# A change to a kernel

A Trainium2 kernel in raw Bass. Each change is traced through the code before it is run; then its result is given, and at the end why.

## The inputs

From the reference program:

~~~python
D_MODEL = 1024
BATCH = 1
SEQ = 256
DEPTH = 1
GRID_W = 64
CTX_LEN = 256
N_Q_HEADS = 8
N_KV_HEADS = 2
HEAD_DIM = 64
GROUP = N_Q_HEADS // N_KV_HEADS
ATTN_DIM = N_Q_HEADS * HEAD_DIM
KV_DIM = N_KV_HEADS * HEAD_DIM
CONV_DIM = D_MODEL - ATTN_DIM
MIX_DIM = ATTN_DIM + CONV_DIM
CONV_K = 3
OFF_K = ATTN_DIM
OFF_V = OFF_K + KV_DIM
OFF_B = OFF_V + KV_DIM
OFF_C = OFF_B + CONV_DIM
OFF_U = OFF_C + CONV_DIM
MIX_IN_DIM = OFF_U + CONV_DIM
D_FF = 2816
N_MOD = 9
ROPE_THETA = 10000.0
Q_BLOCK = 128
ATTN_SCALE = HEAD_DIM ** -0.5
EPS = 1e-6
A_GROUPS = 4
A_GROUP_DIM = 128
A_WIDTH = A_GROUPS * A_GROUP_DIM
CHUNK = 128
N_HEADS = 4
HEAD_DIM_2 = 128
B_WIDTH = N_HEADS * HEAD_DIM_2
KV_LATENT = 256
ROT_DIM = HEAD_DIM_2 // 4
IDX_HEADS = 4
IDX_DIM = 64
IDX_ROT = IDX_DIM // 4
TOPK_MAX = 256
ROPE_THETA_2 = 500000.0
N_BRANCHES = 2
PEER_HEADS = 8
PEER_KEY_DIM = 256
PEER_HALF = PEER_KEY_DIM // 2
N_KEYS = 128
N_EXPERTS = N_KEYS * N_KEYS
PEER_TOPK = 16
PEER_BLOCK = 128
def setup_inputs(seed=0):
    out = dict(first_inputs(seed))
    for name, value in second_inputs(seed + 1).items():
        if name != "x":
            out[name + "_2"] = value
    return out
def setup_inputs(seed=0):
    import zlib
    import numpy as np
    out = dict(_drawn_inputs(seed))
    spreads = {}
    factors = {'norm_ffn1': 3.909,
     'q_norm': 5.591,
     'k_norm': 5.942,
     'attn_out_norm': 3.184,
     'conv_out_norm': 3.26,
     'norm_ffn2': 3.898,
     'norm1_g_2': 2.845,
     'v_norm_g_2': 26.821,
     'v_norm_b_2': 25.757,
     'kv_norm_g_2': 8.0,
     'q_norm_g_2': 8.0,
     'k_norm_g_2': 8.0,
     'norm2_g_2': 37.784,
     'spatial_b_2': 3.754}
    for name, (base, spread) in spreads.items():
        noise = np.random.default_rng([zlib.crc32(name.encode()), seed]).standard_normal(out[name].shape)
        drawn = base * np.exp(spread * noise) if base else spread * noise
        out[name] = __import__('jax').numpy.asarray(drawn.astype(out[name].dtype))
    for name, factor in factors.items():
        out[name] = (out[name] * factor).astype(out[name].dtype)
    return out
~~~

## The kernel

This version passes the check below. Parts that the changes do not touch are left out, as marked.

~~~python
from contextlib import ExitStack
import numpy as np
import concourse.bass as bass
from concourse import mybir
F32 = mybir.dt.float32
U32 = mybir.dt.uint32
I32 = mybir.dt.int32
FR = mybir.dt.float32r
ALU = mybir.AluOpType
ACT = mybir.ActivationFunctionType
AX = mybir.AxisListType.X
EPS = 1e-6
BIG = 1e30
NS = 8
NSP = 4
AHEAD = 3
CV = {}
CVN = 0
for _n, _w in [("c2", 16), ("b_ada", 72), ("g_ffn1", 8), ("g_mix", 8), ("g_ffn2", 8), ("g_fin", 8),
               ("g_n1", 8), ("g_n2", 8), ("conv", 12), ("con", 4),
               ("kvn", 2), ("qn2", 1), ("kn2", 1)]:
    CV[_n] = (CVN, CVN + _w)
    CVN += _w
KC = {}
KCN = 0
for _n, _w in [("ident", 128), ("ones", 128), ("perm2", 128), ("perm3", 128), ("both", 128), ("perm4", 128),
               ("cosn", 128), ("sinn", 128), ("gqk", 256), ("cap", 512), ("iota", 16), ("inv2", 1), ("inv3", 1)]:
    KC[_n] = (KCN, KCN + _w)
# ... lines 29 to 35 left out
class Tally:
    def __init__(self, sem, step=1):
        self.sem, self.step, self.n, self.value, self.counted = sem, step, 0, {}, False
    def to(self, *name):
        self.n += 1
        self.value[name] = self.n * self.step
        return self.sem, self.step
    def also(self, *name):
        self.value[name] = self.n * self.step
    def at(self, *name):
        return self.sem, self.value[name] if self.counted else self.value.get(name, self.step)
# ... lines 47 to 51 left out
    def wait_ge(self, sem, value):
        if self.met.get(sem.name, 0) < value:
            self.met[sem.name] = value
            self.e.wait_ge(sem, value)
# ... lines 56 to 60 left out
class Banks:
    def __init__(self):
        self.of = {}
        self.restart()
    def restart(self):
        self.turn, self.held, self.use, self.i = list(range(6)), set(), {}, 0
    def order(self, turn):
        self.turn, self.i = list(turn), 0
    def take(self, key):
        while True:
            b = self.turn[self.i % len(self.turn)]
            self.i += 1
            if b not in self.held:
# ... lines 74 to 80 stand in the diff
GROUPS = (range(0, 3), range(3, 6), range(6, 8))
def outs(st_, rn):
    if (st_, rn) == ("f1", 1):
        return ([(d, 0, 512) for d in range(JOINT)] + [(d, 0, 256) for d in range(JOINT, 8)]
                + [(d, 256, 512) for d in range(JOINT, 8)])
    return [(d, 0, 512 if st_ == "f1" else 256) for d in range(8)]
def mix_order():
    out = [("proj", "q", c) for c in range(4)] + [("copy", "q"), ("proj", "kv", 0), ("rope", "q", 0), ("rope", "q", 1)]
# ... lines 89 to 158 left out
def peer_order(early, late):
# ... lines 160 to 169 left out
    def more():
        if work:
            out.append(work.pop(0))
            if out[-1][3] == 3:
                routed.add(out[-1][1:3])
# ... lines 175 to 180 left out
        times, before = use.get(n, (0, None))
        buf[t, k] = n, times + 1, before
        use[n] = times + 1, (t, k)
    for c in range(128):
        t, k0 = divmod(2 * c, 128)
        while (t, k0 // 16) not in routed:
            more()
        out.append(("gather", t, k0))
# ... lines 189 to 195 stand in the diff
    out.append(("finish", 1))
    return out, buf
def program(nc, T, out, dbg=None):
    ctx = ExitStack()
    with ctx:
# ... lines 201 to 204 left out
        mm, ac, dv, po = (Tally(sem(n)) for n in ("pe_group", "act_result", "dve_result", "pool_result"))
        s_hi, s_lo = sem("high_part"), sem("low_part")
        s_w = [sem(f"weights_in{i}") for i in range(NS)]
        s_a = [sem(f"ada_rows_in{i}") for i in range(3)]
        s_c, s_c2, s_c3, s_sb = (sem(n) for n in ("vectors_in", "gating_consts_in", "consts_in", "c_rows_in"))
        s_x = [sem("x_in0"), sem("x_in1")]
        s_uk, s_k, s_out, s_aon = sem("wuk_wuv_in"), sem("subkeys_in"), sem("out_stored"), sem("attn_out_gain_in")
        tallies = (mm, ac, dv, po)
        banks = Banks()
        psum = [ctx.enter_context(nc.psum_tensor(f"ps{i}", [128, 512], F32)) for i in range(8)]
        ring = sb("ring", [128, NS, 1024])
        with ExitStack() as once:
            WR, HR, AR = (once.enter_context(nc.sbuf_tensor(n, [128, w], FR))
                          for n, w in (("WR", 8192), ("HR", 8192), ("AR", 11264)))
        WF, HF, AA = (sb(n, [128, w]) for n, w in (("WF", 8192), ("HF", 8192), ("AF", 11264)))
        WS = WR[:, :].rearrange("p (s h c) -> p s h c", s=NSP, h=2)
        Hs = HR[:, :].rearrange("p (h k t) -> p h k t", h=2, k=8)
        XT = sb("XT", [128, 8, 512])
        AB = sb("AB", [128, 6144])
# ... lines 224 to 229 left out
        kc = sb("kc", [128, KCN])
        M = sb("M", [128, 72, 2])
# ... lines 232 to 239 left out
        def K(n):
            return kc[:, KC[n][0]:KC[n][1]]
        def Hp(k, a, b_):
            return Hs[:, 0, k, a:b_], Hs[:, 1, k, a:b_]
        def sq(a, b_):
            return sqf[:, 256 * a:256 * b_]
        def R(a, b_):
            return Rf[:, 256 * a:256 * b_]
        scv = sc2[:, :].rearrange("p (k s) -> p k s", k=8)
        sbc = AB[:, 0:2048].rearrange("p (s k) -> p s k", s=2)
        junk = AB[:, 2048:3072]
        BA = C("b_ada")
# ... lines 252 to 273 left out
        MXR = AR[:, 0:4096].rearrange("p (h k t) -> p h k t", h=2, k=8)
# ... lines 275 to 325 left out
        gate = AB[:, 4352:4608].rearrange("p (a b) -> p a b", a=2)
        av = AB[:, 4608:4864].rearrange("p (a b) -> p a b", a=2)
        D = AB[:, 4864:5888].rearrange("p (s c) -> p s c", s=8)
        at = [8192]
# ... lines 330 to 346 left out
        ijf = take(2, 16)
        oh = take(512)
        isel = take(2, 16)
# ... lines 350 to 358 stand in the diff
        def tile(src, nk, cols, *key):
            at_, parts = 0, []
            while at_ < nk:
                n = min(8, nk - at_)
                parts.append((len(W), at_, n))
                W.append((src[:, at_ * cols:(at_ + n) * cols], n, cols))
# ... lines 365 to 369 left out
                    tile(T[win][j], 8, 128, st_, "gate", j)
                    tile(T[win][22 + j], 8, 128, st_, "up", j)
# ... lines 372 to 375 left out
        ffn_tiles("f1", "f1i", "f1o", F1)
# ... lines 377 to 388 left out
        for s in SEC:
            if s[0] == "proj" and s[1] == "vA":
                tile(T["w2v"][s[2]], 2, 512, "vA", s[2])
            elif s[0] == "proj":
                src = T[s[1]][s[2]] if s[1] in ("wa", "wb") else T["w2"][base2[s[1]] + s[2]]
                tile(src, 8, 128, s[1], s[2])
        for d in range(8):
            tile(T["wo"][d], 8, 128, "wo", d)
        for s in PEER:
            if s[0] == "queries":
# ... lines 399 to 404 stand in the diff
        def halves(m):
            _, nk, cols = W[m]
            return [WS[:, m % NSP, h, 0:nk * cols].rearrange("p (k c) -> p k c", k=nk) for h in range(2)]
        def landed(r):
            return s_w[r % NS], 16 * (r // NS + 1)
        def emptied(key):
            t = ac if ("ps",) + key in ac.value else dv
# ... lines 412 to 420 stand in the diff
        def relu_of(i, p):
            return P2[:, p, :] if i else relu[:, p, :]
        def tensor_program(e):
            q = Once(e)
            banks.restart()
            def bank(*key):
                b, before = banks.take(key)
# ... lines 428 to 433 stand in the diff
                return e.matmul(o, l[1], r[0], start=False, stop=last)
            def project(key, rhs, N, ready):
                o = bank(*key)[:, 0:N]
                n = len(rhs)
                for m, k0, nk in TILES[key]:
                    q.wait_ge(s_lo, m + 1)
                    wh, wl = halves(m)
# ... lines 441 to 445 left out
                mm.also(*key)
            def total(key, N, lhs, part, summed, rest=None, rest_in=None):
                o = bank(*key)[:, 0:N]
                q.wait_ge(*summed)
                x = e.matmul(o, K(lhs), part, start=True, stop=rest is None)
                if rest is not None:
                    q.wait_ge(*rest_in)
# ... lines 453 to 472 stand in the diff
                    if st_ == "f2":
                        for ks in (range(0, 6), range(6, 8)):
                            for w in ("gate", "up"):
                                m = last_tile(st_, w, 0)
                                o = (bank(st_, w, 0) if ks[0] == 0 else bank_of(st_, w, 0))[:, 0:258]
                                q.wait_ge(s_lo, m + 1)
                                wh, wl = halves(m)
                                for k in ks:
                                    q.wait_ge(*dv.at("mo", "raw", k))
                                    x = three(o, (wh[:, k, :], wl[:, k, :]), (raw[0][:, k, :], raw[1][:, k, :]), k == 0, k == 7)
                                if ks[0]:
                                    x.then_inc(*mm.to("w", m))
                                    mm.also(st_, w, 0)
# ... lines 486 to 491 stand in the diff
                                project((st_, w, j), [(raw[0][:, k, :], raw[1][:, k, :]) for k in range(8)], 258,
                                        lambda k: dv.at("mo", "raw", k))
                    for d, a, z in outs(st_, rn):
                        project((st_, "out", rn, d, a), [(Ar[:, 0, k, a:z], Ar[:, 1, k, a:z]) for k in range(len(js))], z - a,
                                lambda k: dv.at(st_, "act", js[k]))
                        if (rn, d, a) == (1, JOINT, 256):
                            total(("rms", st_, 0), 256, "ones", sq(0, 1), po.at("sq", "f1x", 6), sq(2, 3), dv.at("sqlast", "f1x"))
            ffn("f1", 512, F1)
            banks.order(range(8))
            q.wait_ge(s_c3, 32)
            for s in MIX:
                if s[0] == "proj" and s[1] in ("q", "kv"):
                    _, w, c = s
                    nk, n = (2, 512) if w == "q" else (4, 256)
                    if c == 0:
                        for b in range(2):
                            bank(w, b)
                            banks.held.add(banks.of[w, b])
                    m = last_tile(w, c)
                    q.wait_ge(s_lo, m + 1)
                    wh, wl = halves(m)
# ... lines 513 to 576 left out
                elif s[0] == "out":
                    _, w, c = s
# ... lines 579 to 732 left out
            for ks in (range(0, 6), range(6, 8)):
                for d in range(2):
# ... lines 735 to 737 left out
                    wh, wl = halves(m)
# ... lines 739 to 748 left out
            for s in PEER:
# ... lines 750 to 761 left out
                elif s[0] == "route" and s[3] == 0:
                    _, t_, hd, _ = s
# ... lines 764 to 771 left out
                elif s[0] in ("turn_h", "turn_y"):
                    _, t_, h = s
                    o = bank(*s)
                    for k in range(4):
                        kk = 4 * h + k
                        q.wait_ge(*(ac.at("hf", kk) if s[0] == "turn_h" else dv.at("x2", kk)))
                        src = hF[:, kk, :] if s[0] == "turn_h" else xs[kk]
                        x = e.transpose(o[:, 128 * k:128 * k + 128], src[:, 128 * t_:128 * t_ + 128], K("ident"))
                    x.then_inc(*mm.to(*s))
                elif s[0] == "second":
                    _, t_, k0 = s
                    ab = 6 - 2 * t_
                    for k in (k0, k0 + 1):
                        n, times, _ = GB[t_, k]
                        if k == 0:
                            for b in (ab, ab + 1):
                                q.wait_ge(*emptied(banks.use[b]))
# ... lines 789 to 797 left out
        def scalar_program(e):
            q = Once(e)
            done = [0]
            def hi(upto):
                while done[0] < min(upto + 1, NW):
# ... lines 803 to 812 stand in the diff
                q.wait_ge(*mm.at(*key))
                e.copy(dst, src).then_inc(*ac.to("ps", *key))
                ac.also(*key)
# ... lines 816 to 818 left out
            def shifted(key, k, f, ns, sh):
                for s in range(ns):
                    a = slice(256 * s, 256 * s + 256)
                    q.wait_ge(*dv.at(key, "f", k, s))
                    e.activation(Hp(k, a.start, a.stop)[0], F[:, f, a], ACT.Identity, bias=sh[:, s:s + 1]).then_inc(
# ... lines 824 to 844 stand in the diff
                        hi_for(st_, "up", j)
                        if st_ == "f2":
                            q.wait_ge(*dv.at("shift", "gate", j))
                            e.activation(raw_gate(j), raw_gate(j), ACT.Silu, bias=raw_shift(j, 0)).then_inc(*ac.to("silu", j))
                            continue
                        q.wait_ge(*mm.at(st_, "gate", j))
                        if j >= 2:
                            q.wait_ge(*dv.at(st_, "act", j - 2))
                        e.activation(sg[:, j % 2, 0:N], bank_of(st_, "gate", j)[:, 0:N], ACT.Silu).then_inc(
# ... lines 854 to 858 left out
            def squares(key, k, src, ready, first, via):
# ... lines 860 to 864 left out
                e.activation(first if k == 0 else via[0](k), src, ACT.Square).then_inc(*ac.to("sq", key, k))
# ... lines 866 to 893 left out
            for s in MIX:
                if s[0] == "proj":
                    _, w, j = s
# ... lines 897 to 1079 left out
            for s in PEER:
# ... lines 1081 to 1087 left out
                elif s[0] == "route":
                    _, t_, hd, p = s
# ... lines 1090 to 1104 left out
                elif s[0] in ("turn_h", "turn_y"):
                    _, t_, h = s
                    if s[0] == "turn_y":
                        q.wait_ge(*mm.at("row", 0, NE - 1))
# ... lines 1109 to 1112 left out
                    else:
                        e.copy(yN[:, t_, 512 * h:512 * h + 512], bank_of(*s)[:, :]).then_inc(*ac.to("ps", *s))
                    ac.also(*s)
                elif s[0] == "second":
                    _, t_, k0 = s
                    for ks in alone(t_, k0):
                        w_ = av[:, t_, ks[0]:ks[-1] + 1]
                        q.wait_ge(*dv.at("dot", t_, ks[-1]))
                        e.activation(w_, w_, ACT.Gelu_apprx_tanh).then_inc(*ac.to("gelu", t_, ks[0]))
                        q.wait_ge(*dv.at("gate", t_, k0 // 16))
                        q.wait_ge(*ac.now())
                        for k in ks:
                            e.activation(av[:, t_, k:k + 1], av[:, t_, k:k + 1], ACT.Copy,
                                         scale=gate[:, t_, k:k + 1]).then_inc(*ac.to("weight", t_, k))
                        for k in ks:
                            if nd >= 8:
                                q.wait_ge(*mm.at("row", *divmod(nd - 8, 128)))
                            q.wait_ge(*ac.at("weight", t_, k))
                            e.activation(D[:, nd % 8, :], K("ident"), ACT.Copy, scale=av[:, t_, k:k + 1]).then_inc(
                                *ac.to("diag", t_, k))
# ... lines 1133 to 1146 stand in the diff
            def ada_row(i, src, n):
                for s in range(n):
                    o = src if s == n - 1 else junk
                    if o is junk and junked:
                        q.wait_ge(*junked[0])
                    e.tensor_tensor_reduce(o, src, sbc[:, s, :], 1.0, 0.0, ALU.mult, ALU.add,
                                           Mr[:, i, s:s + 1]).then_inc(*dv.to("ada row", i, s))
                    if o is junk:
                        junked[:] = [dv.now()]
            def ada_rows(n):
                for _ in range(n):
# ... lines 1158 to 1161 left out
                    which, j = divmod(i, 8)
# ... lines 1163 to 1165 left out
                    ada_row(i, AB[:, 3072 + 1024 * s_:4096 + 1024 * s_], n_)
                    dv.also("ada used", i)
                    if j == 7:
                        q.wait_ge(*dv.now())
                        e.tensor_tensor(M[:, 8 * which:8 * which + 8, 0:n_], Mr[:, 8 * which:8 * which + 8, 0:n_],
# ... lines 1171 to 1180 stand in the diff
                    q.wait_ge(*dv.now())
                    e.tensor_scalar(M[:, 8 * ch + j, :], Mr[:, 8 * ch + j, :], BA[:, 8 * ch + j:8 * ch + j + 1], None,
                                    ALU.add).then_inc(*dv.to("M", ch, j))
            def recip(key, r, N, inv, mul=None):
                q.wait_ge(*mm.at("rms", *key))
                src = bank_of("rms", *key)[:, 0:N]
                if mul is None:
                    e.tensor_scalar(r, src, inv, EPS, ALU.mult, ALU.add).then_inc(*dv.to("ps", "rms", *key))
                else:
                    q.wait_ge(*dv.now())
                    e.scalar_tensor_tensor(out=r, in0=src, scalar=inv, in1=mul, op0=ALU.mult, op1=ALU.mult).then_inc(
# ... lines 1192 to 1196 left out
            def last_square(key, src, dst, ready, scale=1.0):
                q.wait_ge(*ready)
                e.scalar_tensor_tensor(out=dst, in0=src, scalar=scale, in1=src, op0=ALU.mult, op1=ALU.mult).then_inc(
                    *dv.to("sqlast", key))
                if not isinstance(scale, float):
                    q.wait_ge(*dv.now())
                    e.tensor_scalar(dst, dst, scale, None, ALU.mult).then_inc(*dv.to("sqlast", key))
            def parts(dst, src, *name):
                e.tensor_copy(dst[0], src).then_inc(*dv.to(*name, "hi"))
                q.wait_ge(*dv.now())
                e.tensor_tensor(dst[1], src, dst[0].bitcast(F32), ALU.subtract).then_inc(*dv.to(*name))
            def low_shifted(key, k, f, ns, sh):
                for s in range(ns):
                    a = slice(256 * s, 256 * s + 256)
                    hi, low = Hp(k, a.start, a.stop)
                    q.wait_ge(*ac.at(key, "hi", k, s))
                    e.scalar_tensor_tensor(out=low, in0=F[:, f, a], scalar=sh[:, s:s + 1], in1=hi.bitcast(F32),
                                           op0=ALU.add, op1=ALU.subtract).then_inc(*dv.to(key, "h", k, s))
                dv.also(key, "h", k)
            def modulated(key, gain, ish, ns, r, free_f):
                while ("M", ish + 1) not in dv.value or ada[0] < 8 * ish + 16:
                    ada_rows(1)
                sh, scl = M[:, 8 * ish:8 * ish + 8, :], M[:, 8 * ish + 8:8 * ish + 16, :]
                q.wait_ge(*dv.at("M", ish + 1))
                e.scalar_tensor_tensor(out=co[:, :, 0:ns], in0=scl[:, :, 0:ns], scalar=1.0,
# ... lines 1222 to 1243 stand in the diff
                                       op1=ALU.mult).then_inc(*dv.to("f1", "co", j))
# ... lines 1245 to 1260 stand in the diff
                    Ar = AR[:, :].rearrange("p (h k t) -> p h k t", h=2, k=len(js))
                    for i, j in enumerate(js):
                        lo_for(st_, "gate", j)
                        if rows:
                            ada_rows(1 + (i % 2 == 0))
                        lo_for(st_, "up", j)
                        g_ = sg[:, j % 2, 0:N]
                        if st_ == "f2":
                            g_, u_ = raw_gate(j), raw_up(j)
                            og, ou = bank_of(st_, "gate", j), bank_of(st_, "up", j)
                            q.wait_ge(*mm.at(st_, "gate", j))
                            e.tensor_tensor(g_, og[:, 0:256], R(2, 3), ALU.mult).then_inc(*dv.to("gate", j))
                            e.tensor_copy(raw_shift(j, 0), og[:, 256:257]).then_inc(*dv.to("ps", st_, "gate", j))
                            dv.also("shift", "gate", j)
                            q.wait_ge(*mm.at(st_, "up", j))
                            e.tensor_tensor(u_, ou[:, 0:256], R(2, 3), ALU.mult).then_inc(*dv.to("up", j))
                            e.tensor_copy(raw_shift(j, 1), ou[:, 256:257]).then_inc(*dv.to("ps", st_, "up", j))
                            q.wait_ge(*dv.now())
                            q.wait_ge(*ac.at("silu", j))
# ... lines 1280 to 1286 left out
                        e.tensor_tensor(g_, g_, bank_of(st_, "up", j)[:, 0:N], ALU.mult).then_inc(
                            *dv.to("ps", st_, "up", j))
# ... lines 1289 to 1321 left out
                e.tensor_scalar(r, bank_of("rms", "f1", t_)[:, 0:256], 1.0 / 1024, EPS, ALU.mult, ALU.add).then_inc(
                    *dv.to("ps", "rms", "f1", t_))
# ... lines 1324 to 1332 left out
            def mix_low(t_, k):
                a = slice(256 * t_, 256 * t_ + 256)
                hi, low = Hp(k, a.start, a.stop)
# ... lines 1336 to 1370 left out
                e.tensor_tensor(tmp, src, sin, ALU.mult).then_inc(*dv.to("ps", "rope", *key))
# ... lines 1372 to 1594 left out
            e.tensor_scalar(ra, bank_of("rms", "f2")[:, 0:256], 1.0 / 1024, EPS, ALU.mult, ALU.add).then_inc(
                *dv.to("ps", "rms", "f2"))
# ... lines 1597 to 1600 left out
            e.scalar_tensor_tensor(out=rc, in0=bank_of("rms", "f2g")[:, 0:256], scalar=1.0 / 1024, in1=rc, op0=ALU.mult,
                                   op1=ALU.add).then_inc(*dv.to("ps", "rms", "f2g"))
# ... lines 1603 to 1696 left out
                    e.tensor_tensor(ki, o[:, 0:256], rt[:, 3, :], ALU.mult).then_inc(*dv.to("ps", "rope", w, j))
# ... lines 1698 to 1738 left out
                    e.tensor_scalar(rq, bank_of("rms", "q2")[:, 0:8], 128 * EPS, None, ALU.add).then_inc(
                        *dv.to("ps", "rms", "q2"))
# ... lines 1741 to 1882 left out
                    e.tensor_scalar(gg, gg, small[:, c + 2:c + 3], None, ALU.mult).then_inc(*dv.to("gate", t_, hd))
            for s in PEER:
# ... lines 1885 to 1891 left out
                elif s[0] == "dot":
                    _, t_, k0 = s
                    q.wait_ge(*ac.at("turn_h", t_, 1))
                    for k in (k0, k0 + 1):
                        n, times, _ = GB[t_, k]
# ... lines 1897 to 1909 left out
        def pool_program(e):
            q = Once(e)
            def add_squares(key, n, dst, via):
                for k in range(1, n):
                    q.wait_ge(*ac.at("sq", key, k))
# ... lines 1915 to 1924 stand in the diff
            add_squares("f1", JOINT, sq(0, 2), lambda k: sq(2, 4))
            for t_, key in enumerate(("f1x", "f1c")):
                for k in range(JOINT, 7):
                    q.wait_ge(*ac.at("sq", key, k))
                    q.wait_ge(*po.now())
                    e.tensor_tensor(sq(t_, t_ + 1), sq(t_, t_ + 1), sq(2 + t_, 3 + t_), ALU.add).then_inc(*po.to("sq", key, k))
            q.wait_ge(*mm.at("f1", "out", 1, 7, 256))
            q.wait_ge(s_c3, 32)
            q.wait_ge(*dv.at("M", 8))
            for dst, table, g in ((cq, "cosn", 0), (sq_, "sinn", 1), (ck_, "cosn", 2), (sk_, "sinn", 3)):
                e.tensor_tensor(dst, K(table).rearrange("p (i d) -> p i d", i=2),
                                gqk[:, g, :].unsqueeze(1).broadcast_to([128, 2, 64]), ALU.mult).then_inc(*po.to("tables"))
            e.memset(pad, 0.0).then_inc(*po.to("pad"))
            add_squares("c", 3, sq(0, 1), lambda k: sq(1, 2))
# ... lines 1939 to 1943 left out
                    e.tensor_tensor(sq(o, o + 1), sq(o, o + 1), sq(2 + o, 3 + o), ALU.add).then_inc(*po.to("sq", key, k))
            q.wait_ge(*mm.at("f2", "out", 0, 7, 0))
            e.dma_start(wuk.rearrange("p k c -> p (k c)"), T["wuk"][0]).then_inc(s_uk, 16)
            e.dma_start(wuv.rearrange("p k c -> p (k c)"), T["wuv"][0]).then_inc(s_uk, 16)
# ... lines 1948 to 1967 left out
            for c in range(3):
                q.wait_ge(*ac.at("mg hi", c))
                e.tensor_tensor(mgp[:, 1, 2 * c:2 * c + 2, :], F[:, c, :].rearrange("p (j t) -> p j t", j=2),
                                mgp[:, 0, 2 * c:2 * c + 2, :].bitcast(F32), ALU.subtract).then_inc(*po.to("mg", c))
            add_squares("wo", 7, sq(0, 1), lambda k: sq(1 + (k - 1) % 3, 2 + (k - 1) % 3))
            for s in PEER:
                if s[0] != "gather":
                    continue
                _, t_, k0 = s
                q.wait_ge(*dv.at("idx", t_, k0 // 16))
                for k in (k0, k0 + 1):
                    n, times, before = GB[t_, k]
# ... lines 1980 to 1987 stand in the diff
                    e.indirect_dma_start(gbuf[n], None, T["puv"], bass.IndirectOffsetOnAxis(
# ... lines 1989 to 2014 stand in the diff
                    for i, n in enumerate(("vg", "vb", "bs")):
                        e.dma_start(bc[:, i, :], T[n].partition_broadcast(128)).then_inc(s_c2, 16)
                    e.dma_start(aon, T["aon"].partition_broadcast(128)).then_inc(s_aon, 16)
                    e.dma_start(wsp, T["wsp"]).then_inc(s_c2, 16)
                    e.dma_start(posi, T["pos"].partition_broadcast(128)).then_inc(s_c2, 16)
# ... lines 2020 to 2027 stand in the diff
            for t_ in range(2):
                for h in range(2):
# ... lines 2030 to 2040 left out
        def _(e):
            tensor_program(e)
        @block.vector
        def _(e):
            vector_program(e)
        @block.scalar
        def _(e):
            scalar_program(e)
        @block.gpsimd
        def _(e):
            pool_program(e)
        @block.sync
        def _(e):
# ... lines 2054 to 2108 left out
    mi, w2 = i["w_mix_in"][0], i["w_in_2"][0]
# ... lines 2110 to 2113 left out
    kcst = constants()
# ... lines 2115 to 2134 left out
        "w_ada": tiles(i["w_ada"][0][:, :2048]),
        "w_adaT": i["w_ada"][0].T.reshape(72, 128, 1024), "c": i["c"][0], "cctx": i["c_ctx"], "f1i": tiles(i["w_ffn1_in"][0]), "f1o": tiles(i["w_ffn1_out"][0]),
# ... lines 2137 to 2139 left out
        "w2": tiles(w2r), "w2v": wide(w2[:, 512:1024], 512),
        "wuk": tiles(i["w_uk_2"][0]), "wuv": tiles(i["w_uv_2"][0]),
        "wa": pairs(i["w_a_out_2"][0]), "wb": pairs(i["w_b_out_2"][0]), "wo": tiles(i["w_o_2"][0]),
        "wq": tiles(i["peer_wq_2"][0]),
# ... lines 2144 to 2152 left out
    arrays, T = {}, {}
# ... lines 2154 to 2156 left out
        T[name] = nc.dram_tensor(f"in_{name}", a.shape, mybir.dt.from_np(a.dtype), kind="ExternalInput").ap()
# ... lines 2158 to 2162 left out
~~~

## The check

Each version is built for the chip and then run in the instruction-level simulator with its race detector on. The run must end, and the outputs must be finite and agree with the reference within bounds. A version can fail by a data race, a semaphore race, a deadlock, NaN or inf, wrong values, a read of memory that it has not written, or a refusal by the build. The simulator fills memory that was never written with NaN and refuses most reads of bytes that still belong to an earlier tile. The race detector takes semaphore waits and drains, with what follows from them, as order. Queue order serves between TensorE's matmuls and transposes, except in the row-tile case below; on another engine it does not order a compute instruction's write after an earlier compute instruction's read, whatever the distance. It also counts as data races, when nothing orders them, two engines on one PSUM bank and 32-partition quadrant, reads included; two matmuls from different row tiles of one tiling mode into one bank and quadrant; and two Pool instructions in which different Q7 cores both read or both write the same 16 partitions, the cores being counted from each operand's start partition. A wait on an engine's compute instruction covers its earlier compute instructions. Most reads of SBUF or PSUM bytes last written under another tensor's name are refused, padding included.

## Change 1, to the kernel above

~~~diff
--- before.py
+++ after.py
@@ -74,7 +74,17 @@
                 break
         before, self.use[b], self.of[key] = self.use.get(b), key, b
         return b, before
-ADA = [("pe", 0), ("dve", 5), ("pe", 1), ("dve", 6), ("dve", 7), ("pe", 2), ("pe", 3), ("pe", 4)]
+ADA = ("pe", "pe", "pe", "pe", "pe", "dve", "dve", "dve")
+LOADS = []
+for _n in (5, 0, 6, 1, 2, "w0", "w1", 7, 3, "w2", "w3", 4):
+    LOADS += [("w", int(_n[1]))] if isinstance(_n, str) else [("ada", _n, 0), ("ada", _n, 1)]
+COLS = (5, 6, 0, 1, 2, 7, 3, 4)
+EARLY_LO = 2
+OPEN = [("rows", i) for i in range(4)] + [("ada", 0), ("ada", 1), ("column", 0), ("rms",), ("ada", 2), ("column", 1), ("ada", 3),
+                                          ("column", 2)]
+OPEN += [("f1", j, (0, 1)) for j in COLS[:3]] + [("f1", j, (2,)) for j in COLS[:3]] + [("ada", 4)]
+OPEN += [("f1", j, (3,)) for j in COLS[:3]] + [("column", 3)] + [("f1", j, range(4)) for j in COLS[3:5]] + [("column", 4)]
+OPEN += [("f1", j, range(4)) for j in COLS[5:]]
 JOINT = 3
 BMID = {3: ("qi", 1), 6: ("ki", 0)}
 UNSCALED = ("qi", "ki", "ck")
@@ -189,7 +199,8 @@
         out.append(("dot", t, k0))
         if c == 40:
             out.extend([("turn_y", i // 2, i % 2) for i in range(4)])
-        more()
+        if c % 8 < 5:
+            more()
         out.append(("second", t, k0))
         if c == 67:
             out.append(("finish", 0))
@@ -350,9 +361,7 @@
         gbuf = [AA[:, 6144:8192], AA[:, 4096:6144], HF[:, 4096:6144], HF[:, 6144:8192], work[:, 0:2048], work[:, 2048:4096]]
         gbuf += [AA[:, 2048:4096]]
         NE = len(gbuf)
-        gbuf += [ring[:, i:i + 2, :].rearrange("p s c -> p (s c)") for i in range(0, NS, 2)]
-        gbuf += [r_[:, 2048 * i:2048 * i + 2048] for r_, n in ((WF, 4), (HF, 2)) for i in range(n)]
-        NB = len(gbuf)
+        NB = NE + NS // 2 + NSP + 2
         s_g = [sem(f"row_in{i}") for i in range(NB)]
         PEER, GB = peer_order(NE, NB - NE)
         W, TILES = [], {}
@@ -399,6 +408,17 @@
                 for j in (2 * s[1], 2 * s[1] + 1):
                     tile(T["wq"][j], 8, 128, "wq", j)
         NW = len(W)
+        late = []
+        for i in range(0, NS, 2):
+            m = max(m for m in range(NW) if (2 * len(ADA) + m) % NS in (i, i + 1))
+            assert m > 3
+            late.append((m - AHEAD, s_lo, m, ring[:, i:i + 2, :].rearrange("p s c -> p (s c)")))
+        for i in range(NSP):
+            m = max(m for m in range(NW) if m % NSP == i)
+            late.append((m, mm, m, WF[:, 2048 * i:2048 * i + 2048]))
+        late += [(NW, mm, NW - 1, HF[:, 2048 * i:2048 * i + 2048]) for i in range(2)]
+        late.sort(key=lambda x: x[0])
+        gbuf += [x[3] for x in late]
         NA = 2 * len(ADA)
         def last_tile(*key):
             return TILES[key][-1][0]
@@ -412,9 +432,15 @@
             return t.at("ps", *key)
         def bank_of(*key):
             return psum[banks.of.get(key, 0)]
-        def ada_used(r):
-            who, j = ADA[r // 2]
-            return (mm if who == "pe" else dv).at("ada", j, r % 2)
+        def ring_of(m):
+            return LOADS.index(("w", m)) if m < 4 else NA + m
+        def start_used(r):
+            if LOADS[r][0] == "w":
+                return s_lo, LOADS[r][1] + 1
+            _, j, which = LOADS[r]
+            return (mm if ADA[j] == "pe" else dv).at("ada", j, which)
+        crow = AA[0:1, 0:2048]
+        arow = AA[0:2, 2048:2048 + 8 * 256].rearrange("p (j c) -> p j c", j=8)
         items = [(n // 8, n % 8) for n in range(16)]
         items2 = [(hd, i) for i in range(2) for hd in range(4)]
         KEYS = (128, 256)
@@ -428,6 +454,9 @@
                 if before:
                     q.wait_ge(*emptied(before))
                 return psum[b]
+            def bank_index(*key):
+                bank(*key)
+                return banks.of[key]
             def three(o, l, r, first, last):
                 e.matmul(o, l[0], r[0], start=first, stop=False)
                 e.matmul(o, l[0], r[1], start=False, stop=False)
@@ -453,20 +482,46 @@
                     x = e.matmul(o, K(lhs), rest, start=False, stop=True)
                 x.then_inc(*mm.to(*key))
             q.wait_ge(s_c, 32)
-            q.wait_ge(*ac.at("silu c"))
-            for who, j in ADA[0::1]:
-                if who != "pe":
-                    if j == 7:
-                        total(("rms", "x"), 512, "ones", sq(0, 2), po.at("sq", "x", 6), sq(2, 4), dv.at("sqlast", "x"))
-                    continue
-                o = bank("ada", j)
-                for which in range(2):
-                    r = 2 * ADA.index(("pe", j)) + which
-                    q.wait_ge(*landed(r))
-                    w = ring[:, r % NS, :].rearrange("p (k c) -> p k c", k=8)
-                    for k in range(8):
-                        x = e.matmul(o[:, 2 * which:2 * which + 2], w[:, k, :], scv[:, k, :], start=k == 0, stop=k == 7)
-                    x.then_inc(*mm.to("ada", j, which))
+            for s in OPEN:
+                if s[0] == "rows":
+                    o = bank(*s)
+                    q.wait_ge(s_sb, 32)
+                    e.matmul(o[:, :], K("ones")[0:1, :], crow[:, 512 * s[1]:512 * s[1] + 512], start=True, stop=True).then_inc(
+                        *mm.to(*s))
+                elif s[0] == "ada":
+                    j = s[1]
+                    o = bank("ada", j)
+                    q.wait_ge(*ac.at("silu c"))
+                    for which in range(2):
+                        r = LOADS.index(("ada", j, which))
+                        q.wait_ge(*landed(r))
+                        w = ring[:, r % NS, :].rearrange("p (k c) -> p k c", k=8)
+                        for k in range(8):
+                            x = e.matmul(o[0:2, 128 * which:128 * which + 128], scv[:, k, :], w[:, k, :], start=k == 0, stop=k == 7)
+                        x.then_inc(*mm.to("ada", j, which))
+                elif s[0] == "column":
+                    o = bank("column", s[1])
+                    q.wait_ge(*ac.at("ps", "ada", s[1]))
+                    for which in range(2):
+                        x = e.transpose(o[:, 2 * which:2 * which + 2], arow[:, s[1], 128 * which:128 * which + 128],
+                                        K("ident")[0:2, 0:2])
+                    x.then_inc(*mm.to("column", s[1]))
+                elif s[0] == "rms":
+                    total(("rms", "x"), 512, "ones", sq(0, 2), po.at("sq", "x", 6), sq(2, 4), dv.at("sqlast", "x"))
+                else:
+                    _, k, ms = s
+                    for m in ms:
+                        w_ = ("gate", "up")[m % 2]
+                        if k == COLS[0]:
+                            banks.held.add(bank_index("f1", w_, m // 2))
+                        q.wait_ge(s_lo, m + 1)
+                        wh, wl = halves(m)
+                        q.wait_ge(*dv.at("f1", "h", k))
+                        x = three(bank_of("f1", w_, m // 2)[:, :], (wh[:, k, :], wl[:, k, :]), Hp(k, 0, 512), k == COLS[0], k == COLS[7])
+                        if k == COLS[7]:
+                            x.then_inc(*mm.to("w", m))
+                            mm.also("f1", w_, m // 2)
+            banks.held.clear()
             def ffn(st_, N, rounds):
                 for rn, js in enumerate(rounds):
                     Ar = AR[:, :].rearrange("p (h k t) -> p h k t", h=2, k=len(js))
@@ -486,6 +541,8 @@
                         total(("rms", "mo"), 256, "ones", sq(0, 1), po.at("sq", "mo", 6), sq(1, 2), dv.at("sqlast", "mo"))
                     for j in js:
                         for w in ("gate", "up"):
+                            if st_ == "f1" and j < 2:
+                                continue
                             if st_ == "f1":
                                 project((st_, w, j), [Hp(k, 0, N) for k in range(8)], N, lambda k: dv.at(st_, "h", k))
                             elif j:
@@ -803,10 +860,10 @@
                     m = done[0]
                     done[0] += 1
                     _, nk, cols = W[m]
-                    q.wait_ge(*landed(NA + m))
+                    q.wait_ge(*landed(ring_of(m)))
                     if m >= NSP:
                         q.wait_ge(*mm.at("w", m - NSP))
-                    e.copy(WS[:, m % NSP, 0, 0:nk * cols], ring[:, (NA + m) % NS, 0:nk * cols]).then_inc(s_hi, 1)
+                    e.copy(WS[:, m % NSP, 0, 0:nk * cols], ring[:, ring_of(m) % NS, 0:nk * cols]).then_inc(s_hi, 1)
             def hi_for(*key):
                 hi(last_tile(*key) + AHEAD)
             def evac(dst, key, src):
@@ -824,21 +881,43 @@
                         *ac.to(key, "hi", k, s))
             q.wait_ge(s_c, 32)
             e.activation(sc2[:, :], C("c2"), ACT.Silu).then_inc(*ac.to("silu c"))
-            q.wait_ge(s_sb, 32)
-            e.activation(AB[:, 0:2048], AB[:, 0:2048], ACT.Silu).then_inc(*ac.to("silu rows"))
-            for k in range(7):
+            def silu_rows(i):
+                q.wait_ge(*mm.at("rows", i))
+                e.activation(AB[:, 512 * i:512 * i + 512], bank_of("rows", i)[:, :], ACT.Silu).then_inc(*ac.to("ps", "rows", i))
+            def square_x(k):
                 q.wait_ge(s_x[k // 4], 16)
                 if k > 3:
                     q.wait_ge(*po.at("sq", "x", k - 3))
                 e.activation(sq(0, 2) if k == 0 else F[:, k % 3, :], XT[:, k, :], ACT.Square).then_inc(*ac.to("sq", "x", k))
+            def row_out(j):
+                q.wait_ge(*mm.at("ada", j, 1))
+                e.copy(arow[:, j, :], bank_of("ada", j)[0:2, 0:256]).then_inc(*ac.to("ps", "ada", j))
+            def column(n):
+                shifted("f1", COLS[n], n % 3, 2, M[:, COLS[n], :])
+            silu_rows(0)
+            silu_rows(1)
+            square_x(0)
+            silu_rows(2)
+            square_x(1)
+            silu_rows(3)
+            for k in range(2, 7):
+                square_x(k)
+            row_out(0)
+            row_out(1)
+            hi(1)
+            row_out(2)
             root(("x",), R(0, 2))
-            order = (5, 6, 7, 0, 1, 2, 3, 4)
-            for n in range(9):
-                if n == 7:
-                    hi(AHEAD - 1)
-                if n:
-                    j = order[n - 1]
-                    shifted("f1", j, (n - 1) % 3, 2, M[:, j, :])
+            column(0)
+            column(1)
+            row_out(3)
+            hi(2)
+            column(2)
+            hi(3)
+            column(3)
+            column(4)
+            row_out(4)
+            for n in range(5, 8):
+                column(n)
             def ffn(st_, N, rounds, squares):
                 for rn, js in enumerate(rounds):
                     for j in js:
@@ -1133,14 +1212,16 @@
                             nd += 1
         def vector_program(e):
             q = Once(e)
-            done, ada, junked = [0], [16], []
+            done, ada, junked = [EARLY_LO], [16], []
             def lo(upto):
                 while done[0] < min(upto + 1, NW):
                     m = done[0]
                     done[0] += 1
                     _, nk, cols = W[m]
+                    if m == EARLY_LO:
+                        q.wait_ge(s_lo, EARLY_LO)
                     q.wait_ge(s_hi, m + 1)
-                    e.tensor_tensor(WS[:, m % NSP, 1, 0:nk * cols], ring[:, (NA + m) % NS, 0:nk * cols],
+                    e.tensor_tensor(WS[:, m % NSP, 1, 0:nk * cols], ring[:, ring_of(m) % NS, 0:nk * cols],
                                     WS[:, m % NSP, 0, 0:nk * cols].bitcast(F32), ALU.subtract).then_inc(s_lo, 1)
             def lo_for(*key):
                 lo(last_tile(*key) + AHEAD)
@@ -1171,10 +1252,9 @@
                                         BA[:, 8 * which:8 * which + 8].unsqueeze(2).broadcast_to([128, 8, n_]),
                                         ALU.add).then_inc(*dv.to("M", which))
             def ada_pair(j):
-                p = ADA.index(("dve", j))
-                q.wait_ge(*ac.at("silu rows"))
+                q.wait_ge(*ac.at("ps", "rows", 3))
                 for which, ch in enumerate((1, 0)):
-                    r = 2 * p + which
+                    r = LOADS.index(("ada", j, which))
                     q.wait_ge(*landed(r))
                     ada_row(8 * ch + j, ring[:, r % NS, :], 2)
                     dv.also("ada", j, which)
@@ -1222,22 +1302,27 @@
                                        in1=C(gain).unsqueeze(2).broadcast_to([128, 8, ns]), op0=ALU.add,
                                        op1=ALU.mult).then_inc(*dv.to(key, "co"))
             q.wait_ge(s_c, 32)
+            last_square("x", XT[:, 7, :], sq(2, 4), (s_x[1], 16))
             ada_pair(5)
-            last_square("x", XT[:, 7, :], sq(2, 4), (s_x[1], 16))
             ada_pair(6)
-            ada_pair(7)
+            def made(j):
+                q.wait_ge(*mm.at("column", j))
+                for which, ch in enumerate((1, 0)):
+                    x = e.tensor_scalar(M[:, 8 * ch + j, :], bank_of("column", j)[:, 2 * which:2 * which + 2],
+                                        BA[:, 8 * ch + j:8 * ch + j + 1], None, ALU.add)
+                    x.then_inc(*dv.to("M", ch, j))
+                dv.also("ps", "column", j)
+            made(0)
             recip(("x",), R(0, 2), 512, 1.0 / 1024)
-            order = (5, 6, 7, 0, 1, 2, 3, 4)
-            for n, j in enumerate(order):
-                if n == 7:
-                    lo(AHEAD - 1)
-                if j < 5:
-                    q.wait_ge(*mm.at("ada", j, 1))
-                    for which, ch in enumerate((1, 0)):
-                        x = e.tensor_scalar(M[:, 8 * ch + j, :], bank_of("ada", j)[:, 2 * which:2 * which + 2],
-                                            BA[:, 8 * ch + j:8 * ch + j + 1], None, ALU.add)
-                        x.then_inc(*dv.to("M", ch, j))
-                    dv.also("ps", "ada", j)
+            for n, j in enumerate(COLS):
+                if n == 1:
+                    made(1)
+                if n == 3:
+                    lo(2)
+                    ada_pair(7)
+                    lo(3)
+                if n in (4, 6, 7):
+                    made({4: 2, 6: 3, 7: 4}[n])
                 q.wait_ge(*dv.at("M", 0, j))
                 e.scalar_tensor_tensor(out=co[:, j, :], in0=M[:, 8 + j, :], scalar=1.0,
                                        in1=C("g_ffn1")[:, j:j + 1].broadcast_to([128, 2]), op0=ALU.add,
@@ -1245,16 +1330,15 @@
                 q.wait_ge(*dv.now())
                 q.wait_ge(*ac.at("root", "x"))
                 if n >= 3:
-                    q.wait_ge(*dv.at("f1", "h", order[n - 3]))
+                    q.wait_ge(*dv.at("f1", "h", COLS[n - 3]))
                 for s in range(2):
                     a = slice(256 * s, 256 * s + 256)
                     e.scalar_tensor_tensor(out=F[:, n % 3, a], in0=XT[:, j, a], scalar=co[:, j, s:s + 1],
                                            in1=R(0, 2)[:, a], op0=ALU.mult, op1=ALU.mult).then_inc(
                                                *dv.to("f1", "f", j, s))
                 if n:
-                    jj = order[n - 1]
-                    low_shifted("f1", jj, (n - 1) % 3, 2, M[:, jj, :])
-            low_shifted("f1", 4, 7 % 3, 2, M[:, 4, :])
+                    low_shifted("f1", COLS[n - 1], (n - 1) % 3, 2, M[:, COLS[n - 1], :])
+            low_shifted("f1", COLS[7], 7 % 3, 2, M[:, COLS[7], :])
             def ffn(st_, N, rounds, im, rows, after):
                 ns = N // 256
                 for rn, js in enumerate(rounds):
@@ -1915,10 +1999,13 @@
                     q.wait_ge(*po.now())
                     e.tensor_tensor(dst, dst, via(k), ALU.add).then_inc(*po.to("sq", key, k))
             add_squares("x", 7, sq(0, 2), lambda k: F[:, k % 3, :])
+            for m in range(EARLY_LO):
+                q.wait_ge(s_hi, m + 1)
+                e.tensor_tensor(WS[:, m, 1, :], ring[:, ring_of(m) % NS, :], WS[:, m, 0, :].bitcast(F32), ALU.subtract).then_inc(s_lo, 1)
             for i in range(16, 72):
                 s_ = (i - 16) % 3
                 if i < 19:
-                    q.wait_ge(s_c, 32)
+                    q.wait_ge(*dv.at("ada", 7, 1))
                 else:
                     q.wait_ge(*dv.at("ada used", i - 3))
                 e.dma_start(AB[:, 3072 + 1024 * s_:4096 + 1024 * s_], T["w_adaT"][i]).then_inc(s_a[s_], 16)
@@ -1980,8 +2067,11 @@
                     if before:
                         q.wait_ge(*mm.at("row", *before))
                     elif n >= NE:
-                        q.wait_ge(s_lo, NW)
-                        q.wait_ge(*mm.at("wq", 15))
+                        _, by, m, _ = late[n - NE]
+                        if by is mm:
+                            q.wait_ge(*mm.at("w", m))
+                        else:
+                            q.wait_ge(s_lo, m + 1)
                     else:
                         q.wait_ge(*dv.at("peer", "h", 7))
                         q.wait_ge(*mm.at("turn_h", 1, 1))
@@ -1989,26 +2079,26 @@
                         ap=idx[:, t_, k:k + 1], axis=0)).then_inc(s_g[n], 16)
         def sync_program(e):
             q = Once(e)
+            for i, n in enumerate(("c", "cctx")):
+                e.dma_start(crow[:, 1024 * i:1024 * i + 1024], T[n].partition_broadcast(1)).then_inc(s_sb, 16)
+            e.dma_start(kc[:, 0:KC["ones"][1]], T["kcst"][:, 0:KC["ones"][1]]).then_inc(s_c, 16)
             e.dma_start(cv[:, :], T["cvec"]).then_inc(s_c, 16)
-            e.dma_start(K("ones"), T["kcst"][:, KC["ones"][0]:KC["ones"][1]]).then_inc(s_c, 16)
-            for i, n in enumerate(("c", "cctx")):
-                e.dma_start(sbc[:, i, :], T[n].partition_broadcast(128)).then_inc(s_sb, 16)
-            for p, (who, j) in enumerate(ADA):
-                if p == 2:
-                    for k in range(0, 8, 4):
-                        e.dma_start(XT[:, k:k + 4, :], T["xT"][:, k:k + 4, :]).then_inc(s_x[k // 4], 16)
-                for which, ch in enumerate((1, 0)):
-                    r = 2 * p + which
-                    if r >= NS:
-                        q.wait_ge(*ada_used(r - NS))
-                    e.dma_start(ring[:, r % NS, :], T["w_ada"][8 * ch + j] if who == "pe" else T["w_adaT"][8 * ch + j]).then_inc(
-                        s_w[r % NS], 16)
+            for k in range(0, 8, 4):
+                e.dma_start(XT[:, k:k + 4, :], T["xT"][:, k:k + 4, :]).then_inc(s_x[k // 4], 16)
+            for r, load in enumerate(LOADS):
+                if r >= NS:
+                    q.wait_ge(*start_used(r - NS))
+                if load[0] == "w":
+                    src = W[load[1]][0]
+                else:
+                    _, j, which = load
+                    src = T["w_ada" if ADA[j] == "pe" else "w_adaT"][8 * (1 - which) + j]
+                e.dma_start(ring[:, r % NS, :], src).then_inc(s_w[r % NS], 16)
             first_mo, first_wq = TILES["gb", 0][0][0], TILES["wq", 0][0][0]
-            for m in range(NW):
+            for m in range(4, NW):
                 src, nk, cols = W[m]
                 r = NA + m
-                if m == 1:
-                    e.dma_start(kc[:, 0:KC["ones"][0]], T["kcst"][:, 0:KC["ones"][0]]).then_inc(s_c3, 16)
+                if m == 6:
                     e.dma_start(kc[:, KC["ones"][1]:KCN], T["kcst"][:, KC["ones"][1]:KCN]).then_inc(s_c3, 16)
                 if m == first_mo:
                     q.wait_ge(*dv.at("M", 8))
@@ -2020,8 +2110,8 @@
                 if m == first_wq + 1:
                     q.wait_ge(*dv.at("merged", 3))
                     e.dma_start(skw, T["sk"]).then_inc(s_k, 16)
-                if r - NS < NA:
-                    q.wait_ge(*ada_used(r - NS))
+                if r - NS < len(LOADS):
+                    q.wait_ge(*start_used(r - NS))
                 else:
                     q.wait_ge(s_lo, m - NS + 1)
                 e.dma_start(ring[:, r % NS, 0:nk * cols], src).then_inc(s_w[r % NS], 16)
~~~

### Trace

1. The hunks, in order:
 - Constants: `ADA` becomes a tuple by index; new `LOADS`, `COLS`, `EARLY_LO = 2`, `OPEN`.
 - `peer_order`: `more()` runs only if `c % 8 < 5`.
 - `NB` and `gbuf`: the late buffers are built after `W` and sorted by release.
 - `ring_of`, `start_used`, `crow`, `arow`: new views of `ring` and `AA`.
 - Tensor program: rows, ada, column, rms and the first f1 products follow `OPEN`; `ffn` skips f1 with j < 2.
 - Scalar: silu of rows from PSUM, `row_out`, new order of `hi`.
 - Vector: `lo` starts at 2, `made` reads `column` banks.
 - Pool: low parts of tiles 0 and 1; AB fill waits for ada 7; the late gather wait is per buffer.
 - Sync: c rows go to `crow`, the first constants DMA covers `ident` to `ones`, start loads follow `LOADS`, the tile loop starts at 4, and the `s_c3` DMAs change.

2. Ring slots. `LOADS` holds 5:0-1, 0:2-3, 6:4-5, 1:6-7, 2:8-9, w0:10, w1:11, 7:12-13, 3:14-15, w2:16, w3:17, 4:18-19, so 20 entries. NA = 16, and `ring_of(4)` = 20, which continues the count. Is any slot refilled early? r=8 (slot 0) waits on r=0, ada 5 on the DVE; r=10 waits on r=2, the PE's ada 0; r=18 waits `s_lo` 1; r=19 waits `s_lo` 2. For m=4, r=20 and `start_used(12)` is ada 7; for m=11, `start_used(19)`; for m=12, `s_lo` 5 covers tile 4. `landed(20)` is slot 4 at 16·3 = 48, the third load there after r=4 and r=12. The slots agree.

3. `s_lo` by two engines. Pool increments for m=0 and m=1 after `s_hi`; the DVE at m=2 does `q.wait_ge(s_lo, EARLY_LO)` before adding. Can `s_lo` 3 be reached without tile 0? No, the DVE's increment follows both Pool increments through that wait.

4. PSUM banks under `turn` 0..5. Rows 0-3 take 0-3, ada0 4, ada1 5, column0 0, rms 1, ada2 2, column1 3, ada3 4, column2 5. Each reuse waits `emptied(before)`: rows and ada are `("ps", ...)` in `ac`, column and rms in `dv`. Then gate 0 takes 0, up 0 takes 1, gate 1 takes 2, all held; ada4 takes 3, up 1 takes 4, column3 5, column4 3. `banks.held.clear()` follows. In an ada bank the second half's start clears written bits only; per the Trainium skill's PSUM page the data of the finished first half stays. The single copy of `[0:2, 0:256]` waits for `ada j, 1`. This is sound.

5. New operands. Rows: stationary `K("ones")[0:1, :]`, moving `crow` [1, 512] in fp32, one bank of output. Columns: a [2,128] fp32 transpose with a 2x2 identity to [128,2]. Who writes `ident` before it? Sync now does `kc[:, 0:KC["ones"][1]]` with `s_c`, and the tensor program waits `s_c` 32 first (this DMA and `cv`). `crow` is written by two DMAs with `s_sb`, and the wait is 32. `arow` is written by the ScalarE under `AA` and read after `ac.at("ps", "ada", j)`. These close.

6. Start-up cycle question. ACT does `row_out(2)` before `root`; ada2 on PE follows rms, which needs Pool's squares and the DVE's last square, neither of which waits for `root`. The DVE's `made(0)` needs column 0, which needs `row_out(0)`; ACT issues that before anything waiting on `recip`. At DVE n=3, `lo(2)` needs ACT's `hi(2)`, which sits after `column(0)`, `column(1)` and `row_out(3)`; those need F at n=0 and n=1, and ada3, which PE issues after column 1. Load w2 (r=16) needs ada2 only, and the four loads just before it need ada 6 and ada 1. At n=6, `made(3)` needs column 3, which PE reaches after f1 products for 5, 6 and 0, whose low parts are done by n=3, and after ada 4, whose loads need only `s_lo` 2. No cycle in the opening.

7. The constants semaphore `s_c3`. Before, sync issued two DMAs at m=1: `kc[:, 0:KC["ones"][0]]` and `kc[:, KC["ones"][1]:KCN]`, each `.then_inc(s_c3, 16)`, total 32. After, the first is removed, since those columns went into the `s_c` load, and `if m == 6:` guards one DMA only:
 `e.dma_start(kc[:, KC["ones"][1]:KCN], T["kcst"][:, KC["ones"][1]:KCN]).then_inc(s_c3, 16)`.
 The semaphore's total becomes 16. Does the loop pass m=6 more than once? No, `range(4, NW)` meets it once. Does a hunk alter the waits? The tensor program keeps `q.wait_ge(s_c3, 32)` after `ffn("f1", 512, F1)` and `banks.order(range(8))`; the Pool program keeps `q.wait_ge(s_c3, 32)` before the `tables` products. Neither line is in the diff. `Once` starts from `met` 0 for this semaphore, so the wait is emitted. The Trainium skill's DMA page states that a completed DMA brings its full increment of 16, so nothing in this DMA reaches 32. In the printed code no other line names `s_c3` as an increment; the omitted lines belonged to a version whose two DMAs already made up the awaited 32.

8. Consequence. PE stops before the `MIX` loop, Pool stops before `tables`. The DVE then waits for the `rms` product that PE issues inside the `MIX` loop, ACT waits for the DVE's reciprocal, and sync waits for ring slots freed by the DVE. No engine increments `s_c3` again, so all wait for ever.

9. Remaining places, briefly. `late` has 4 ring, 4 WF and 2 HF buffers, matching `NB - NE` = 10; each gather waits for its own last tile. The throttled `more()` is backed by `while (t, k0 // 16) not in routed`. The AB row fill at i < 19 now waits for `ada 7, 1` of the DVE, which has no dependence on Pool beyond tiles 0 and 1. These come after or beside the stop and do not alter it.

10. Weighing. The opening schedule's slots, banks and `s_lo` counts close on their waits. The `s_c3` wait for 32 against a total of 16 is met on every schedule, after the first feed-forward block, and no earlier fault was found. The forecast is a hang at that wait.

Verdict before the run: it deadlocks (chance of passing: 3 in 100).

### Result

The version deadlocked.

~~~text
DeadlockException: Deadlock detected!
simulate(): machine quiescent with 18 timeline(s) still parked — deadlock:
  core 0 I-11291: parked on SemWait { wait: SyncWait { sync_type: semaphore, id: 102, ant_name: Some("dve_result"), wait_mode: sem_ge_imm, wait_value: Some(280), wait_reg: None }, receive_overhead_ns: 8 }
  core 0 I-13723: parked on SemWait { wait: SyncWait { sync_type: semaphore, id: 119, ant_name: Some("consts_in"), wait_mode: sem_ge_imm, wait_value: Some(32), wait_reg: None }, receive_overhead_ns: 8 }
  core 0 I-15125: parked on SemWait { wait: SyncWait { sync_type: semaphore, id: 105, ant_name: Some("low_part"), wait_mode: sem_ge_imm, wait_value: Some(91), wait_reg: None }, receive_overhead_ns: 0 }
  core 0 I-2078: parked on SemWait { wait: SyncWait { sync_type: semaphore, id: 119, ant_name: Some("consts_in"), wait_mode: sem_ge_imm, wait_value: Some(32), wait_reg: None }, receive_overhead_ns: 12 }
  core 0 I-8236: parked on SemWait { wait: SyncWait { sync_type: semaphore, id: 100, ant_name: Some("pe_group"), wait_mode: sem_ge_imm, wait_value: Some(110), wait_reg: None }, receive_overhead_ns: 7 }
[cut]
~~~

## Trying a fix

Step 7 found this: two timelines, I-13723 and I-2078, are parked on `consts_in` for 32, while the single DMA at `m == 6` supplies 16. A repair can restore a total of 32; splitting that load also serves any wait in left-out lines. The message is cut.

~~~diff
--- before.py
+++ after.py
@@ -2100,5 +2100,6 @@
                 r = NA + m
                 if m == 6:
-                    e.dma_start(kc[:, KC["ones"][1]:KCN], T["kcst"][:, KC["ones"][1]:KCN]).then_inc(s_c3, 16)
+                    for a, z in ((KC["ones"][1], KC["cap"][0]), (KC["cap"][0], KCN)):
+                        e.dma_start(kc[:, a:z], T["kcst"][:, a:z]).then_inc(s_c3, 16)
                 if m == first_mo:
                     q.wait_ge(*dv.at("M", 8))
~~~

The two loads cover the same columns once, without overlap, and together bring `s_c3` to 32, so both printed waits are met only when all constants have landed. The early `ident` and `ones` load stays under `s_c`. The remaining risk is a fault that the stop hid: the sorted `late` buffers with their separate waits, or the throttled `more()`, both depend partly on left-out lines. That risk is moderate. Chance of passing: 80 in 100.

The patched version passed the check.

The run confirms that a total of 32 on `s_c3` lets the version end with right values; it was not run on a chip. It does not show that a left-out line waits on `s_c3`. The patch cures the fault: both waits still cover every column after `ones`. It gives up the single late constants load, for one DMA more. Setting the two printed waits to 16 would mend the same count, provided that no left-out line waits for more.

## Why change 1 failed

The rule is that a wait for at least a count can be met only if the increments issued add up to that count or more. It comes from the code's arithmetic and the Trainium skill's DMA page, on which a DMA's full increment here is 16. Before the change the second DMA at `m == 1` made the waits reachable. A chip would hang too: no other increment of `s_c3` is printed.

The trace in hindsight. The forecast was right. Step 7 decided it. Step 8's stop is borne out by 18 parked timelines, though its "all wait for ever" was only sketched.

Step 4's bank list holds on a recount. Step 1 is loose where it calls `ring_of` and `start_used` views: they are functions. Step 9 is false in "which has no dependence on Pool beyond tiles 0 and 1": the DVE runs `ada_pair(7)` after `recip(("x",), ...)`, which waits for the `rms` product and so for Pool's squares of `x`. Pool issues those squares before its AB fill, so this makes no cycle. Step 7's reliance on omitted lines was stated openly. The patched version settles the questions of steps 2 to 6 and 9 for the simulator: it differs from the failing one only in the split constants load, and its run showed no second fault.

To carry over. When a change moves or merges DMAs that increment one semaphore, add up that semaphore's increments again and compare the total with each wait on it, including waits in programs that the diff does not touch.
